# A change to a kernel

A Trainium2 kernel in raw Bass. Each change is traced through the code before it is run; then its result is given, and at the end why.

## The inputs

From the reference program:

~~~python
D_MODEL = 1024
BATCH = 1
SEQ = 256
DEPTH = 1
N_HEADS = 8
HEAD_DIM = 64
ATTN_WIDTH = N_HEADS * HEAD_DIM
CONV_WIDTH = D_MODEL // 2
CONV_KERNEL = 31
MOBA_BLOCK = 256
MOBA_TOPK = 3
Q_CHUNK = 64
D_FF = 4 * D_MODEL
EPS = 1e-6
IN_COLS = 3 * ATTN_WIDTH + 2 * CONV_WIDTH + 2 * D_MODEL
kernel_name = "hybrid_moba_conformer_conv_block"
_drawn_inputs = setup_inputs
def setup_inputs(seed: int = 0) -> dict:
    key = jax.random.key(seed)
    ks = jax.random.split(key, 20)
    n = jax.random.normal
    f = jnp.float32
    return {
        "x": n(ks[0], (BATCH, SEQ, D_MODEL), f),
        "g_mix": 1.0 + 0.02 * n(ks[1], (DEPTH, D_MODEL), f),
        "w_in": n(ks[2], (DEPTH, D_MODEL, IN_COLS), f) * D_MODEL ** -0.5,
        "b_glu": 0.02 * n(ks[3], (DEPTH, 2 * CONV_WIDTH), f),
        "w_dw": n(ks[4], (DEPTH, CONV_KERNEL, CONV_WIDTH), f) * CONV_KERNEL ** -0.5,
        "b_dw": 0.02 * n(ks[5], (DEPTH, CONV_WIDTH), f),
        "ln_g": 1.0 + 0.02 * n(ks[6], (DEPTH, CONV_WIDTH), f),
        "ln_b": 0.02 * n(ks[7], (DEPTH, CONV_WIDTH), f),
        "w_conv_pw": n(ks[8], (DEPTH, CONV_WIDTH, D_MODEL), f) * CONV_WIDTH ** -0.5,
        "b_conv_pw": 0.02 * n(ks[9], (DEPTH, D_MODEL), f),
        "w_attn_up": n(ks[10], (DEPTH, ATTN_WIDTH, D_MODEL), f) * ATTN_WIDTH ** -0.5,
        "w_out": n(ks[11], (DEPTH, D_MODEL, D_MODEL), f) * D_MODEL ** -0.5,
        "g_ffn": 1.0 + 0.02 * n(ks[12], (DEPTH, D_MODEL), f),
        "w_ff1": n(ks[13], (DEPTH, D_MODEL, D_FF), f) * D_MODEL ** -0.5,
        "w_ff2": n(ks[14], (DEPTH, D_FF, D_MODEL), f) * D_FF ** -0.5,
        "g_final": 1.0 + 0.02 * n(ks[15], (D_MODEL,), f),
    }
def setup_inputs(seed=0):
    import zlib
    import numpy as np
    out = dict(_drawn_inputs(seed))
    spreads = {}
    factors = {'g_mix': 6.01,
     'b_glu': 8.0,
     'b_dw': 12.966,
     'ln_g': 26.14,
     'ln_b': 26.5,
     'b_conv_pw': 18.977,
     'g_ffn': 8.832,
     'g_final': 8.102}
    for name, (base, spread) in spreads.items():
        noise = np.random.default_rng([zlib.crc32(name.encode()), seed]).standard_normal(out[name].shape)
        drawn = base * np.exp(spread * noise) if base else spread * noise
        out[name] = __import__('jax').numpy.asarray(drawn.astype(out[name].dtype))
    for name, factor in factors.items():
        out[name] = (out[name] * factor).astype(out[name].dtype)
    return out
~~~

## The kernel

This version passes the check below. Parts that the changes do not touch are left out, as marked.

~~~python
from contextlib import ExitStack
import concourse.bass as bass
from concourse import mybir
P = 128
T = 256
TT = T // P
D = 1024
KD = D // P
HEADS, HD = 8, 64
A = HEADS * HD
C = D // 2
CC = C // P
TAPS = 31
F = 4 * D
W = 512
HK = 4
# ... lines 17 to 19 left out
SLOTS = 4
WARM = 7
AHEAD = 3
AHEAD_LOOP = 2
# ... lines 24 to 26 left out
UG, Q, K, V, GA, GC = 1, 2, 3, 4, 5, 7
U_ATTN = 2 * len(ORDER)
U_CONV = U_ATTN + 2
U_OUT = U_CONV + 2
U_FF = U_OUT + 4
FB = F // W
U_LOOP = U_FF + 2
U_LAST = U_LOOP + 4 * (FB - 1)
# ... lines 35 to 50 stand in the diff
CONV = [(tap, c) for tap in range(1, 10) for c in (0, 1)]
CONV += [(tap, c) for tap in range(1, 10) for c in (2, 3)]
# ... lines 53 to 59 stand in the diff
BF16 = mybir.dt.bfloat16
ALU = mybir.AluOpType
ACT = mybir.ActivationFunctionType
AX = mybir.AxisListType
V_BGLU, V_BDW, V_LNG, V_LNB, V_GFFN = 0, 8, 12, 16, 20
VROWS = 28
DW_ROWS = 112
def conv_share(step):
    first = sum(CONV_AT[m] for m in CONV_AT if m < step)
    return range(first, first + CONV_AT.get(step, 0))
def evacuated(b, t):
    return TT * TAKEN.index(b) + t + 1
# ... lines 72 to 74 left out
def build(nc, x, g_mix, w_in, b_glu, w_dw, b_dw, ln_g, ln_b, w_conv_pw, b_conv_pw,
# ... lines 76 to 98 left out
        b, half = divmod(n, 2)
        col = (ORDER[0] + part) * W + b * W // 2
        return win_v[:, HK * half:HK * half + HK, col:col + W // 2]
    with ExitStack() as ctx:
        def sb(name, shape, dt=F32):
            return ctx.enter_context(nc.sbuf_tensor(name, shape, dt))
        def sem(name):
            return ctx.enter_context(nc.semaphore(name))
        raw = sb("raw", [P, SLOTS, HK, W])
        w_hi = sb("w_hi", [P, SLOTS, HK, W], F32R)
        w_lo = sb("w_lo", [P, SLOTS, HK, W], F32R)
        a_both = sb("a_both", [P, KD, 2, T], F32R)
        a_hi, a_lo = a_both[:, :, 0], a_both[:, :, 1]
# ... lines 112 to 114 left out
        nat = sb("nat", [P, TT, D])
        gates = sb("gates", [P, 2, TT, D])
        v_nat = sb("v_nat", [P, TT, A])
        rstd_row = sb("rstd_row", [P, T])
# ... lines 119 to 121 left out
        PAD = TAPS - 1
        z = sb("z", [P, CC, PAD + T])
        conv = sb("conv", [P, CC, T])
        silu_x = sb("silu_x", [P, CC, T])
        gmix = sb("gmix", [P, KD])
        vec = sb("vec", [P, VROWS])
        dw = sb("dw", [P, TAPS * CC])
# ... lines 129 to 137 left out
        rstd = sb("rstd", [P, 3 + TT, TT])
# ... lines 139 to 145 left out
        psums = sb("psums", [P, PAIRS, 4])
        rinv = sb("rinv", [P, PAIRS, 4])
        root = sb("root", [P, 1])
        gmix_rows = o_t[0:KD, 2, 0:P]
# ... lines 150 to 155 stand in the diff
        hid = nat[:, 0, :].rearrange("p (c t) -> p c t", c=4)
        hid_sq = nat[:, 1, :].rearrange("p (c t) -> p c t", c=4)
# ... lines 158 to 165 stand in the diff
            bank = 2 + p // 2 * 2
            return ps[:, bank:bank + 2, 256 * (p % 2):256 * (p % 2) + 256]
        def early_rows(p, pairs=1):
            return ps[:, 6:8, P * p:P * p + P * pairs]
# ... lines 170 to 173 left out
        def moment_row(m):
            row = ps[:, SB0, m * T:m * T + T].rearrange("p (c t) -> p c t", c=1)
            return row.to_broadcast([P, 2, T])
# ... lines 177 to 198 left out
        gmix_tr = sem("gmix_tr")
        gmix_made = sem("gmix_made")
        zero_made = sem("zero_made")
        tile_done = sem("tile_done")
        block_tile = sem("block_tile")
        vec_full = sem("vec_full")
        dw_full = sem("dw_full")
        bc_full = sem("bc_full")
        hi_made = sem("hi_made")
        lo_made = sem("lo_made")
        used = sem("used")
        const_made = sem("const_made")
        ident_made = sem("ident_made")
        vec_tr = sem("vec_tr")
        dw_tr = sem("dw_tr")
        vec_made = sem("vec_made")
        x_tr = sem("x_tr")
        xt_hi = sem("xt_hi")
        xt_lo = sem("xt_lo")
        sq_made = sem("sq_made")
        ms_made = sem("ms_made")
# ... lines 220 to 226 stand in the diff
        conv_step = sem("conv_step")
        part_first = sem("part_first")
        tap_made = sem("tap_made")
        tap_added = sem("tap_added")
# ... lines 231 to 245 left out
        row_tr = sem("row_tr")
        row_made = sem("row_made")
# ... lines 248 to 344 left out
        def _(pool):
# ... lines 346 to 362 left out
            pool.wait_ge(part_first, CC)
            for i in range(1, TAPS - TAPS_DVE):
                pool.wait_ge(tap_made, CC * i)
                if i > 1:
                    pool.wait_ge(tap_added, 16 * (i - 1))
                nc.gpsimd.dma_start(conv_part, tap_out(i - 1), accum_op=ALU.add).then_inc(tap_added, 16)
# ... lines 369 to 371 left out
        def _(act):
            act.dma_start(gmix_rows, g_mix.rearrange("l (c p) -> (l c) p", p=P)).then_inc(gmix_full, 16)
            for row, v in ((V_BGLU, b_glu), (V_BDW, b_dw), (V_LNG, ln_g), (V_LNB, ln_b), (V_GFFN, g_ffn)):
                rows = v.shape[1] // P
                act.dma_start(o_t[row:row + rows, 0, 0:P], v.rearrange("l (c p) -> (l c) p", p=P)).then_inc(vec_full, 16)
            def high(n):
                act.wait_ge(raw_full[n % SLOTS], raw_count(n))
                if n >= SLOTS:
                    act.wait_ge(used, n - SLOTS + 1)
                part = slice(0, HK) if n > 3 else slice(2, HK)
                nc.scalar.copy(w_hi[:, n % SLOTS, part], raw[:, n % SLOTS, part]).then_inc(hi_made, 1)
            act.wait_ge(zero_made, 1)
            nc.scalar.activation(first_sig[:], zero_b[:, 0:1], ACT.Sigmoid)
# ... lines 385 to 395 stand in the diff
                    nc.scalar.copy(w_hi[:, 0, 1], raw[:, 0, 1]).then_inc(first_hi[1], 1)
                if pair == 1:
                    high(0)
                if pair == 2:
                    act.wait_ge(second_full, 32)
                    nc.scalar.copy(w_hi[:, 1, 0:2], raw[:, 1, 0:2]).then_inc(second_hi, 1)
            high(1)
            act.wait_ge(third_full, 32)
            nc.scalar.copy(w_hi[:, 2, 0:2], raw[:, 2, 0:2]).then_inc(third_hi, 1)
# ... lines 405 to 410 left out
            nc.scalar.copy(w_hi[:, 3, 0:2], raw[:, 3, 0:2]).then_inc(fourth_hi, 1)
            def queries_out():
                act.wait_ge(used, 2 * Q + 2)
                for half in range(2):
                    bank = Q_BANKS[2 * half]
                    nc.scalar.copy(qk_t[:, 0, 2 * half:2 * half + 2], ps[:, bank:bank + 2, T:2 * T]).then_inc(q_cross, 1)
            def take(b, t):
                if t == 0 and b >= V:
# ... lines 419 to 440 stand in the diff
                    bank = K_BANKS[2 * half]
                    nc.scalar.copy(qk_t[:, 1, 2 * half:2 * half + 2], ps[:, bank:bank + 2, T:2 * T]).then_inc(k_cross, 1)
            def exps(p):
                act.wait_ge(nbias_made, p // 2 * 2 + 2)
# ... lines 445 to 447 left out
                for h in range(2):
                    nc.scalar.activation(rows[:, 256 * h:256 * h + 256], late_rows(p)[:, h], ACT.Exp,
                                         bias=nbias[:, p, h:h + 1], scale=q_scale[:, 1:2], accum_out=psums[:, p, h:h + 1])
                for h in range(2):
                    last = nc.scalar.activation(rows[:, 512 + 128 * h:640 + 128 * h], early_rows(p)[:, h], ACT.Exp,
                                                bias=nbias[:, p, 2 + h:3 + h], scale=q_scale[:, 0:1],
# ... lines 454 to 465 left out
            def o_out(group):
                act.wait_ge(tap_added, 16 * 5)
                act.wait_ge(pv_done, group + 1)
                nc.scalar.copy(o_t[:, 2 * group:2 * group + 2], o_group(group)).then_inc(ot_made, 1)
# ... lines 470 to 474 left out
            def tap_products(step):
                for tap in TAPS_ACT.get(step, ()):
                    act.wait_ge(z_made, CC)
                    i = tap - TAPS_DVE
                    for c in range(CC):
                        w = tap * CC + c
                        dst = tap_out(i - 1)[:, c] if i else conv_part[:, c]
                        nc.scalar.activation(dst, z[:, c, tap:tap + T], ACT.Copy,
                                             scale=dw[:, w:w + 1]).then_inc(tap_made if i else part_first, 1)
            def set_bias(col):
                act.wait_ge(bias_full, 16)
                for t in range(TT):
                    act.wait_ge(m_attn, 2 * col + t + 1)
                    nc.scalar.copy(ps[:, 2 * (1 - col) + t], bias_bc[:, col * W:col * W + W]).then_inc(bias_set, 1)
            for n in range(U_LOOP):
# ... lines 490 to 530 stand in the diff
                    high(n + AHEAD + 1)
                    nc.scalar.activation(first_sig[:], zero_b[:, 0:1], ACT.Exp)
                    for p in range(PAIRS - 1):
                        exps(p)
                if n == 2 * GA + 1:
                    take(GA, 0)
                    exps(PAIRS - 1)
                    take(GA, 1)
                    high(n + AHEAD)
# ... lines 540 to 560 left out
                if n == S_SILU:
                    act.wait_ge(o_lo, 1)
                    for c in range(CC):
                        act.wait_ge(zc_made, c // 2 + 1)
                        nc.scalar.activation(o_t[:, c], conv[:, c], ACT.Sigmoid, bias=vec[:, V_LNB + c:V_LNB + c + 1],
                                             scale=vec[:, V_LNG + c:V_LNG + c + 1]).then_inc(silu_sig, 1)
                    for half in range(2):
                        act.wait_ge(silu_made, half + 1)
                        pair = slice(2 * half, 2 * half + 2)
                        nc.scalar.copy(b_hi[:, CC + 2 * half:CC + 2 * half + 2], silu_x[:, pair]).then_inc(cz_hi, 1)
                if n in (U_CONV + 1, U_OUT):
                    col, bank = n - U_CONV - 1, (TB, SB0)[n - U_CONV - 1]
# ... lines 573 to 575 left out
                if n in (U_OUT + 3, U_FF):
                    half = 0 if n == U_OUT + 3 else 1
                    act.wait_ge(h_tr, half + 1)
                    for c in range(4):
                        k = 4 * half + c
                        nc.scalar.activation(b_hi[:, k], chunks(2 - 2 * half)[:, c], ACT.Copy,
                                             scale=vec[:, V_GFFN + k:V_GFFN + k + 1]).then_inc(h_hi, 1)
# ... lines 583 to 600 left out
            for t in range(TT):
                for col in range(2):
                    nc.scalar.activation(ps[:, 2 * t + col], res[:, t, col * W:col * W + W], ACT.Copy,
                                         scale=ms[:, 1, t:t + 1]).then_inc(sums_set, 1)
# ... lines 605 to 626 left out
            def last_root():
                act.wait_ge(sq_made, 2 * TT + 5)
                act.wait_ge(mean_part, 3)
                nc.scalar.activation(root[:], sq_sum[:, 2, 4:5], ACT.Sqrt, bias=sq_sum[:, 1, 3:4],
                                     scale=1.0 / D).then_inc(root_made, 1)
            def scaled_out(t, at):
                act.wait_ge(rstd_made, 3 + t)
                act.wait_ge(y_scaled, 2 + 3 * t)
                nc.scalar.activation(res[:, t, at:D], gates[:, 0, t, at:D], ACT.Copy,
                                     scale=rstd[:, 3 + t, 0:1]).then_inc(out_made_act, 1)
# ... lines 637 to 648 left out
        def _(dve):
            def low(n):
                dve.wait_ge(hi_made, n + 1)
                nc.vector.tensor_tensor(w_lo[:, n % SLOTS], raw[:, n % SLOTS], w_hi[:, n % SLOTS].bitcast(F32),
                                        ALU.subtract).then_inc(lo_made, 1)
            nc.vector.memset(zero_b[:], 0.0).then_inc(zero_made, 1)
            def low_pair(n, pair, made):
                part = slice(2 * pair, 2 * pair + 2)
                nc.vector.tensor_tensor(w_lo[:, n, part], raw[:, n, part], w_hi[:, n, part].bitcast(F32),
                                        ALU.subtract).then_inc(made, 1)
            for part in range(2):
                cols = slice(part * W // 2, (part + 1) * W // 2)
                dve.wait_ge(first_parts[part], 16)
                nc.vector.tensor_copy(w_hi[:, 0, 0, cols], raw[:, 0, 0, cols]).then_inc(first_hi[0], 1)
# ... lines 663 to 669 stand in the diff
                if pair == 0:
                    for k in range(2):
                        dve.wait_ge(first_hi[k], 2 - k)
                        nc.vector.tensor_tensor(w_lo[:, 0, k], raw[:, 0, k], w_hi[:, 0, k].bitcast(F32),
                                                ALU.subtract).then_inc(first_lo, 1)
                if pair == 1:
                    dve.wait_ge(hi_made, 1)
                    low_pair(0, 1, lo_made)
                if pair == 2:
                    dve.wait_ge(second_hi, 1)
                    low_pair(1, 0, second_lo)
                if pair == 3:
                    dve.wait_ge(hi_made, 2)
                    low_pair(1, 1, lo_made)
            dve.wait_ge(third_hi, 1)
            low_pair(2, 0, third_lo)
            dve.wait_ge(hi_made, 3)
# ... lines 687 to 701 stand in the diff
                    nc.vector.scalar_tensor_tensor(out=conv[:, c], in0=z[:, c, tap:tap + T], scalar=dw[:, w:w + 1],
                                                   in1=conv[:, c], op0=ALU.mult, op1=ALU.add).then_inc(conv_step, 1)
            def late_max(group):
                dve.wait_ge(mask_made, 1)
                dve.wait_ge(scored, 2 * group + 2)
                for p in (2 * group, 2 * group + 1):
                    late = late_rows(p)
                    nc.vector.tensor_tensor(late[:, :, P:2 * P], late[:, :, P:2 * P], mask[:], ALU.add).then_inc(masked, 1)
# ... lines 710 to 712 left out
            def early_max():
                dve.wait_ge(scored, PAIRS)
                for group in range(2):
                    rows = early_rows(2 * group, 2)
                    both = mask[:].rearrange("p (h s) k -> p h (s k)", h=1).to_broadcast([P, 2, 2 * P])
                    nc.vector.tensor_tensor(rows, rows, both, ALU.add).then_inc(first_masked, 1)
# ... lines 719 to 726 left out
            def queries_sum():
                for half in range(2):
                    bank = Q_BANKS[2 * half]
                    dve.wait_ge(q_cross, half + 1)
                    part = qk_t[:, 0, 2 * half:2 * half + 2]
                    nc.vector.tensor_tensor(part, ps[:, bank:bank + 2, 0:T], part, ALU.add).then_inc(q_made, 1)
            def keys_sum():
                dve.wait_ge(row_made, 1)
                row = rstd_row[:].rearrange("p (c t) -> p c t", c=1).to_broadcast([P, 2, T])
                for half in range(2):
                    bank = K_BANKS[2 * half]
                    dve.wait_ge(k_cross, half + 1)
                    part = qk_t[:, 1, 2 * half:2 * half + 2]
                    nc.vector.tensor_tensor(part, ps[:, bank:bank + 2, 0:T], part, ALU.add).then_inc(k_sum, 1)
                for half in range(2):
                    dve.wait_ge(k_sum, half + 1)
                    part = qk_t[:, 1, 2 * half:2 * half + 2]
                    nc.vector.tensor_tensor(part, part, row, ALU.mult).then_inc(k_made, 1)
# ... lines 745 to 747 left out
            def tile_products(n, t):
                if t == 0:
                    dve.wait_ge(tile_done, n - U_CONV + 1)
# ... lines 751 to 765 stand in the diff
                    for at, t in ((0, 1), (2, 0)):
                        nc.vector.tensor_scalar(q_neg[:, at:at + 2], rstd[:, 0, t:t + 1].to_broadcast([P, 2]), -SCALE, None,
                                                ALU.mult).then_inc(q_scaled, 1)
                if n == S_SCORES:
# ... lines 770 to 775 left out
                if n == S_PART:
                    dve.wait_ge(tap_added, 16 * (TAPS - TAPS_DVE - 1))
                    dve.wait_ge(conv_step, (TAPS_DVE - 1) * CC)
                    nc.vector.tensor_tensor(conv[:], conv[:], conv_part, ALU.add).then_inc(conv_made, 1)
                if n == S_LN:
                    dve.wait_ge(conv_tr, 1)
                    for t in range(TT):
                        nc.vector.bn_stats(stats[:, t], ps[:, TB + t]).then_inc(ln_chain, 1)
# ... lines 784 to 789 left out
                if n == S_SILU:
                    dve.wait_ge(moments_tr, 1)
                    for half in range(2):
                        pair = slice(2 * half, 2 * half + 2)
# ... lines 794 to 801 left out
                    for half in range(2):
                        dve.wait_ge(silu_sig, 2 * half + 2)
                        dve.wait_ge(silu_lin, 2 * half + 2)
                        pair = slice(2 * half, 2 * half + 2)
                        nc.vector.tensor_tensor(silu_x[:, pair], silu_x[:, pair], o_t[:, pair], ALU.mult).then_inc(silu_made, 1)
                    for half in range(2):
                        pair = slice(2 * half, 2 * half + 2)
# ... lines 809 to 820 left out
                if n in (U_CONV + 1, U_OUT):
                    col, bank = n - U_CONV - 1, (TB, SB0)[n - U_CONV - 1]
                    for t in range(TT):
                        dve.wait_ge(m_hi, 2 * col + t + 1)
                        tok = slice(t * P, t * P + P)
# ... lines 826 to 828 left out
                if n in (U_CONV, U_CONV + 1):
                    col = n - U_CONV
                    dve.wait_ge(m_attn, 2 * col + 2)
                    for t in range(TT):
# ... lines 833 to 837 left out
                        nc.vector.tensor_tensor(part, part, gates[:, 1, t, col * W:col * W + W], ALU.add).then_inc(merged, 1)
# ... lines 839 to 847 left out
                if n in (U_OUT + 2, U_OUT + 3):
                    col = n - U_OUT - 2
                    for t in range(TT):
                        tile_products(n, t)
                        part = res[:, t, col * W:col * W + W]
                        nc.vector.tensor_tensor(part, ps[:, 2 * (1 - col) + t], part, ALU.add).then_inc(res2, 1)
                if n == U_FF:
                    dve.wait_ge(sq_made, 2 * TT)
                    nc.vector.tensor_scalar(ms[:, 1], sq_sum[:, 1, 0:TT], 1.0 / D, EPS, ALU.mult, ALU.add).then_inc(ms_made, 1)
                    dve.wait_ge(ms_made, 3)
                    nc.vector.reciprocal(rsq[:], ms[:, 1]).then_inc(rsq_made, 1)
                if n == S_QSUM:
# ... lines 860 to 869 stand in the diff
                if n == S_SCORES + 1:
                    inverse(3)
                conv_products(n)
                if n == S_SCORES:
                    inverse(2)
                if n == S_OLO:
                    dve.wait_ge(o_hi, 1)
                    nc.vector.tensor_tensor(b_lo[:, 0:CC], o_t[:], b_hi[:, 0:CC].bitcast(F32),
                                            ALU.subtract).then_inc(o_lo, 1)
            def hidden_sum(crosses):
                for half in range(2):
                    pair = slice(2 * half, 2 * half + 2)
                    dve.wait_ge(cross_made, crosses + (half + 1))
                    nc.vector.tensor_tensor(hid[:, pair], ps[:, TB + 2 * half:TB + 2 * half + 2, 0:T], hid[:, pair],
                                            ALU.add).then_inc(sum_made, 1)
            def hidden_square(blocks):
                dve.wait_ge(sum_made, blocks * 2)
                nc.vector.scalar_tensor_tensor(out=hid_sq, in0=hid, scalar=0.0, in1=hid, op0=ALU.max,
                                               op1=ALU.mult).then_inc(square_made, 1)
# ... lines 889 to 943 left out
        def _(pe):
            def transpose(dst, src):
                return nc.tensor.transpose(dst, src, ident[0:src.shape[0], 0:src.shape[0]])
            def products(slot, k, hi, lo, bank, t, start, stop, seeded=False):
                dst = ps[:, bank]
                tok = slice(t * P, t * P + P)
# ... lines 950 to 955 left out
            def unit(n, hi, lo, first, bank, start, stop, between=None, place=HK - 1, tiles=None,
                     seeded=False, free=None):
                weights(n)
                for t in range(TT):
                    if free is not None:
                        pe.wait_ge(evac, free[t])
                    for k in range(HK):
                        last = products(n % SLOTS, k, hi[:, first + k], lo[:, first + k], bank(t), t,
                                        start and k == 0, stop and k == HK - 1, seeded)
                        if tiles is not None and t == 0 and k == HK - 1:
                            last.then_inc(tiles, 1)
                        if t == 0 and k == place and between is not None:
                            between()
                last.then_inc(used, 1)
            pe.wait_ge(zero_made, 1)
            for _ in range(WARM):
# ... lines 972 to 1031 stand in the diff
                        rows = slice(HD * h, HD * h + HD)
                        dst = (late_rows(p) if s else early_rows(p))[:, h]
                        last = nc.tensor.matmul(dst, qk_t[rows, 0, p, s * P:s * P + P],
                                                qk_t[rows, 1, p, 0:keys], start=True, stop=True)
                last.then_inc(scored, 1)
            def probs_transposed(p):
                pe.wait_ge(exp_made, PAIRS)
                pe.wait_ge(norm_made, p + 1)
                for h in range(2):
                    for blk, at in enumerate((512 + P * h, 256 * h, 256 * h + P)):
                        o = 768 * p + (3 * h + blk) * P
                        last = transpose(ps[:, 2 + o // W, o % W:o % W + P], probs_of[p][:, at:at + P])
                return last
            def values(p):
                pe.wait_ge(pt_made, p // 2 + 1)
                for kb in range(2):
                    for h in range(2):
                        head = slice(HD * (2 * p + h), HD * (2 * p + h) + HD)
                        at = 768 * (p % 2) + 3 * h * P + 2 * P * kb
# ... lines 1051 to 1074 stand in the diff
                        nc.tensor.matmul(ps[:, banks[c]], w_hi[:, n % SLOTS, k, cols],
                                         a_both[:, kk].rearrange("p a t -> p (a t)"), start=kk == 0, stop=False)
                    for k in range(HK):
# ... lines 1078 to 1085 stand in the diff
                for t in range(TT):
                    for c in range(CC):
                        last = transpose(ps[:, TB + t, c * P:c * P + P], conv[:, c, t * P:t * P + P])
                last.then_inc(conv_tr, 1)
# ... lines 1090 to 1096 stand in the diff
                    pe.wait_ge(q_made, 2)
                if n == 2:
# ... lines 1099 to 1119 stand in the diff
                    for p in range(PAIRS):
                        scores(p)
                if n == S_PROBS:
                    for group in range(2):
                        probs_transposed(2 * group)
                        probs_transposed(2 * group + 1).then_inc(p_tr, 1)
                if n == S_VALUES:
                    pe.wait_ge(evac, evacuated(V, 1))
# ... lines 1128 to 1130 left out
            def moments_transposed():
                pe.wait_ge(stats_made, 1)
                pe.wait_ge(rstd_made, 2)
# ... lines 1134 to 1252 left out
~~~

## The check

Each version is built for the chip and then run in the instruction-level simulator with its race detector on. The run must end, and the outputs must be finite and agree with the reference within bounds. A version can fail by a data race, a semaphore race, a deadlock, NaN or inf, wrong values, a read of memory that it has not written, or a refusal by the build. The simulator fills memory that was never written with NaN and refuses most reads of bytes that still belong to an earlier tile.

## Change 1, to the kernel above

~~~diff
--- before.py
+++ after.py
@@ -35,16 +35,16 @@
 UNITS = U_LAST + 2
 assert U_LOOP % SLOTS == 0
 S_VEC = 1
-GLU_AT = {2: 0, 4: 1}
-Q_BANKS = (0, 1, 4, 5)
+S_UNITS = 3
+U_BANKS = ((0, 1, 2, 3), (4, 5, 6, 7))
+Q_BANKS = (0, 1, 2, 3)
 S_QSCALE, S_QSUM, S_KSUM = 6, 6, 8
-K_BANKS = (2, 3, 6, 7)
-S_ROW = 3
+K_BANKS = (4, 5, 6, 7)
 S_SCORES, S_PROBS, S_VALUES = 9, 13, 14
 PAIRS = HEADS // 2
 S_OLO = 15
 S_PART = 15
-TAKEN = (0, 1, V, GA, 6, 7, 8)
+TAKEN = (V, GA, 6, 7, 8)
 BLOCK_BANK = {0: 0, 1: 2, V: 0, GA: 0, 6: 0, 7: 0, 8: 6}
 S_LN = 16
 S_SILU = U_ATTN
@@ -53,7 +53,7 @@
 TAPS_ACT = {5: (24,), 6: (25, 26), 7: (27, 28), 8: (29,), 9: (30,)}
 TAPS_DVE = TAPS - sum(len(taps) for taps in TAPS_ACT.values())
 CONV += [(tap, c) for tap in range(10, TAPS_DVE) for c in range(4)]
-CONV_AT = {2: 6, 3: 12, 4: 9, 5: 9, 6: 6, 7: 5, 8: 2, 9: 6, 10: 7, 11: 13, 12: 7, 13: 3, 14: 7}
+CONV_AT = {2: 5, 3: 9, 4: 7, 5: 8, 6: 5, 7: 4, 8: 2, 9: 8, 10: 8, 11: 13, 12: 7, 13: 4, 14: 12}
 assert len(CONV) == sum(CONV_AT.values()) == (TAPS_DVE - 1) * 4
 F32 = mybir.dt.float32
 F32R = mybir.dt.float32r
@@ -150,6 +150,7 @@
         vec_rows = o_t[0:VROWS, 0, 0:P]
         dw_rows = o_t[0:TAPS * CC, 1, 0:P]
         bias_bc = gfin_bc
+        u_t = nat[:].rearrange("p b (c t) -> p b c t", c=4)
         conv_part = silu_x[:]
         probs_of = (nat[:, 0, 0:768], nat[:, 1, 0:768], gates[:, 1, 0, 0:768], gates[:, 1, 1, 0:768])
         probs_t_of = (probs_t[:], qk_t[:].rearrange("p a c t -> p (a c t)")[:, 0:2 * 768])
@@ -158,8 +159,7 @@
         ps = ctx.enter_context(nc.psum_tensor("ps", [P, 8, W], F32))
         TB, SB0 = 4, 6
         def x_chunk(k):
-            bank = (4, 5, 2, 2, 3, 3, 7, 7)[k]
-            return ps[:, bank, k % 2 * T:k % 2 * T + T]
+            return ps[:, 4 + k // 2, k % 2 * T:k % 2 * T + T]
         def tile_chunks(bank, t):
             return ps[:, bank + t, :].rearrange("p (c t) -> p c t", c=4)
         def late_rows(p):
@@ -220,7 +220,9 @@
         rstd_made = sem("rstd_made")
         evac = sem("evac")
         gate_made = sem("gate_made")
-        glu_tr = sem("glu_tr")
+        u_cross = sem("u_cross")
+        u_sum = sem("u_sum")
+        u_scaled = sem("u_scaled")
         glu_sig = sem("glu_sig")
         z_made = sem("z_made")
         conv_first = sem("conv_first")
@@ -385,11 +387,11 @@
             def square_input(t):
                 nc.scalar.activation(nat[:, t], res[:, t], ACT.Square, accum_out=sq_sum[:, 0, t:t + 1]).then_inc(sq_made, 1)
             act.wait_ge(gmix_tr, 1)
-            nc.scalar.copy(gmix[:], ps[:, SB0, 0:KD]).then_inc(gmix_made, 1)
+            nc.scalar.copy(gmix[:], ps[:, 0, 0:KD]).then_inc(gmix_made, 1)
             act.wait_ge(gmix_made, 1)
             for pair in range(4):
                 for k in (2 * pair, 2 * pair + 1):
-                    act.wait_ge(x_tr, 1 if k == 0 else pair + 2)
+                    act.wait_ge(x_tr, pair + 1)
                     nc.scalar.activation(a_hi[:, k], x_chunk(k), ACT.Copy, scale=gmix[:, k:k + 1]).then_inc(xt_hi, 1)
                 if pair == 0:
                     act.wait_ge(first_full, 32)
@@ -419,22 +421,39 @@
                     act.wait_ge(block_tile, b - V + 1)
                 else:
                     act.wait_ge(used, 2 * b + 2)
-                if b == 0:
-                    act.wait_ge(rstd_made, 1)
                 if b == GA:
                     act.wait_ge(tap_added, 16 * 4)
                 if b == GA:
                     dst, fn = gates[:, 0, t, 0:W], ACT.Copy
                 elif b == GA + 1:
                     dst, fn = gates[:, 0, t, W:D], ACT.Copy
-                elif b < 2:
-                    dst, fn = nat[:, t, b * W:b * W + W], ACT.Copy
                 elif b == V:
                     dst, fn = v_nat[:, t], ACT.Copy
                 else:
                     g, col = divmod(b - GA, 2)
                     dst, fn = gates[:, g, t, col * W:col * W + W], ACT.Sigmoid
                 nc.scalar.activation(dst, ps[:, BLOCK_BANK[b] + t], fn, scale=rstd[:, 0, t:t + 1]).then_inc(evac, 1)
+            def units_out(b):
+                act.wait_ge(used, 2 * b + 2)
+                if b == 0:
+                    act.wait_ge(sq_made, TT)
+                for pair in (2, 0):
+                    bank = U_BANKS[b][pair]
+                    nc.scalar.copy(u_t[:, b, pair:pair + 2], ps[:, bank:bank + 2, T:2 * T]).then_inc(u_cross, 1)
+            def units_sigmoid(b):
+                act.wait_ge(u_scaled, 2 * b + 1)
+                act.wait_ge(vec_made, 1)
+                for i in range(2):
+                    c = 2 * b + i
+                    nc.scalar.activation(conv[:, c], u_t[:, b, 2 + i], ACT.Sigmoid,
+                                         bias=vec[:, V_BGLU + CC + c:V_BGLU + CC + c + 1]).then_inc(glu_sig, 1)
+            def first_taps(b):
+                act.wait_ge(vec_made, 2)
+                act.wait_ge(const_made, 4)
+                for c in (2 * b, 2 * b + 1):
+                    act.wait_ge(z_made, c + 1)
+                    nc.scalar.activation(conv[:, c], z[:, c, 0:T], ACT.Identity, scale=dw[:, c:c + 1],
+                                         bias=vec[:, V_BDW + c:V_BDW + c + 1]).then_inc(conv_first, 1)
             def keys_out():
                 act.wait_ge(used, 2 * K + 2)
                 for half in range(2):
@@ -490,41 +509,32 @@
                 if n == U_ATTN + 1:
                     set_bias(0)
                 if n == S_VEC:
-                    take(0, 0)
-                    take(0, 1)
+                    units_out(0)
+                    high(AHEAD)
                     act.wait_ge(vec_tr, 1)
-                    nc.scalar.copy(vec[:], ps[:, SB0, P:P + VROWS]).then_inc(vec_made, 1)
+                    nc.scalar.copy(vec[:], ps[:, 7, 0:VROWS]).then_inc(vec_made, 1)
                     act.wait_ge(dw_tr, 1)
-                    nc.scalar.copy(dw[:], ps[:, SB0 + 1, P:P + TAPS * CC]).then_inc(vec_made, 1)
-                    high(AHEAD)
-                if n and n + AHEAD < U_LOOP + AHEAD_LOOP and n not in GLU_AT and n not in (S_SCORES + 1, S_SCORES + 2, S_SCORES + 3, S_PROBS, S_OLO):
+                    nc.scalar.copy(dw[:], ps[:, 7, P:P + TAPS * CC]).then_inc(vec_made, 1)
+                    act.wait_ge(row_tr, 1)
+                    nc.scalar.copy(rstd_row[:], ps[:, 7, T:2 * T]).then_inc(row_made, 1)
+                if n and n + AHEAD < U_LOOP + AHEAD_LOOP and n not in (S_SCORES + 1, S_SCORES + 2, S_SCORES + 3, S_PROBS, S_OLO):
                     high(n + AHEAD)
-                if n in GLU_AT:
-                    act.wait_ge(vec_made, 1)
-                    for c in (2 * GLU_AT[n], 2 * GLU_AT[n] + 1):
-                        act.wait_ge(glu_tr, c + 1)
-                        nc.scalar.activation(conv[:, c], ps[:, TB + c, T:2 * T], ACT.Sigmoid,
-                                             bias=vec[:, V_BGLU + CC + c:V_BGLU + CC + c + 1]).then_inc(glu_sig, 1)
-                    high(n + AHEAD)
-                    act.wait_ge(vec_made, 2)
-                    act.wait_ge(const_made, 4)
-                    for c in (2 * GLU_AT[n], 2 * GLU_AT[n] + 1):
-                        act.wait_ge(z_made, c + 1)
-                        nc.scalar.activation(conv[:, c], z[:, c, 0:T], ACT.Identity, scale=dw[:, c:c + 1],
-                                             bias=vec[:, V_BDW + c:V_BDW + c + 1]).then_inc(conv_first, 1)
+                if n == S_VEC:
+                    units_sigmoid(0)
+                if n == S_VEC + 1:
+                    first_taps(0)
+                if n == S_UNITS:
+                    units_out(1)
+                if n == S_UNITS + 1:
+                    units_sigmoid(1)
+                    first_taps(1)
                 if n == U_CONV:
                     set_bias(1)
                 tap_products(n)
-                if n == S_ROW:
-                    act.wait_ge(row_tr, 1)
-                    nc.scalar.copy(rstd_row[:], ps[:, SB0, 0:T]).then_inc(row_made, 1)
                 if n == 2 * K + 1:
                     keys_out()
                 elif n == 2 * Q + 1:
                     queries_out()
-                elif n == 3:
-                    take(1, 0)
-                    take(1, 1)
                 if n == S_SCORES:
                     take(V, 0)
                     take(V, 1)
@@ -663,7 +673,7 @@
             dve.wait_ge(gmix_made, 1)
             for pair in range(4):
                 for k in (2 * pair, 2 * pair + 1):
-                    dve.wait_ge(xt_hi, k + 1 if pair == 0 else 2 * pair + 2)
+                    dve.wait_ge(xt_hi, 2 * pair + 2)
                     nc.vector.scalar_tensor_tensor(out=a_lo[:, k], in0=x_chunk(k), scalar=gmix[:, k:k + 1],
                                                    in1=a_hi[:, k].bitcast(F32), op0=ALU.mult,
                                                    op1=ALU.subtract).then_inc(xt_lo, 1)
@@ -687,15 +697,42 @@
             low_pair(2, 1, lo_made)
             dve.wait_ge(sq_made, TT)
             nc.vector.tensor_scalar(ms[:, 0], sq_sum[:, 0, 0:TT], 1.0 / D, EPS, ALU.mult, ALU.add).then_inc(ms_made, 1)
+            def units_sum(b):
+                for i, pair in enumerate((2, 0)):
+                    bank = U_BANKS[b][pair]
+                    part = u_t[:, b, pair:pair + 2]
+                    dve.wait_ge(u_cross, 2 * b + i + 1)
+                    nc.vector.tensor_tensor(part, ps[:, bank:bank + 2, 0:T], part, ALU.add).then_inc(u_sum, 1)
+            def units_scale(b):
+                dve.wait_ge(row_made, 1)
+                row = rstd_row[:].rearrange("p (c t) -> p c t", c=1).to_broadcast([P, 2, T])
+                for i, pair in enumerate((2, 0)):
+                    part = u_t[:, b, pair:pair + 2]
+                    dve.wait_ge(u_sum, 2 * b + i + 1)
+                    nc.vector.tensor_tensor(part, part, row, ALU.mult).then_inc(u_scaled, 1)
+            def gated(b):
+                dve.wait_ge(vec_made, 1)
+                dve.wait_ge(u_scaled, 2 * b + 2)
+                for i in range(2):
+                    c = 2 * b + i
+                    dve.wait_ge(glu_sig, c + 1)
+                    nc.vector.scalar_tensor_tensor(out=z[:, c, PAD:PAD + T], in0=u_t[:, b, i],
+                                                   scalar=vec[:, V_BGLU + c:V_BGLU + c + 1], in1=conv[:, c],
+                                                   op0=ALU.add, op1=ALU.mult).then_inc(z_made, 1)
             dve.wait_ge(fourth_hi, 1)
             low_pair(3, 0, fourth_lo)
+            units_sum(0)
             dve.wait_ge(hi_made, 4)
             low_pair(3, 1, lo_made)
+            units_scale(0)
+            gated(0)
             def conv_products(step):
                 for m in conv_share(step):
                     tap, c = CONV[m]
                     if tap == 1:
+                        dve.wait_ge(vec_made, 2)
                         dve.wait_ge(conv_first, c + 1)
+                        dve.wait_ge(z_made, c // 2 * 2 + 2)
                     else:
                         dve.wait_ge(conv_step, conv_before(m) + 1)
                     w = tap * CC + c
@@ -751,15 +788,9 @@
                 else:
                     dve.wait_ge(used, n + 1)
             for n in range(U_LOOP):
-                if n in GLU_AT:
-                    dve.wait_ge(vec_made, 2)
-                    for c in (2 * GLU_AT[n], 2 * GLU_AT[n] + 1):
-                        dve.wait_ge(glu_sig, c + 1)
-                        nc.vector.scalar_tensor_tensor(out=z[:, c, PAD:PAD + T], in0=ps[:, TB + c, 0:T],
-                                                       scalar=vec[:, V_BGLU + c:V_BGLU + c + 1], in1=conv[:, c],
-                                                       op0=ALU.add, op1=ALU.mult).then_inc(z_made, 1)
-                    dve.wait_ge(z_made, 2 * GLU_AT[n] + 2)
-                    dve.wait_ge(const_made, 4)
+                if n == S_UNITS:
+                    units_sum(1)
+                    units_scale(1)
                 if n == S_QSCALE:
                     dve.wait_ge(rstd_made, 1)
                     nc.vector.tensor_scalar(q_scale[:], rstd[:, 0, 0:TT], SCALE, None, ALU.mult).then_inc(q_scaled, 1)
@@ -860,10 +891,10 @@
                     queries_sum()
                 if n == S_KSUM:
                     keys_sum()
-                if n == S_LN:
-                    low(n + AHEAD - 1)
-                if n and n + AHEAD < U_LOOP + AHEAD_LOOP and n != S_LN - 1:
+                if n and n + AHEAD < U_LOOP + AHEAD_LOOP:
                     low(n + AHEAD)
+                if n == S_UNITS:
+                    gated(1)
                 if n == S_SCORES:
                     inverse(0)
                     inverse(1)
@@ -972,60 +1003,73 @@
                 nc.tensor.matmul(ps[:, 0], zero_b[:, 0:P], zero_b[:], start=True, stop=True)
             pe.wait_ge(ident_made, 1)
             pe.wait_ge(gmix_full, 16)
-            transpose(ps[:, SB0, 0:KD], gmix_rows).then_inc(gmix_tr, 1)
+            transpose(ps[:, 0, 0:KD], gmix_rows).then_inc(gmix_tr, 1)
             for t in range(TT):
                 pe.wait_ge(x_full[t], 16)
                 for k in range(KD):
                     last = transpose(x_chunk(k)[:, t * P:t * P + P], res[:, t, k * P:k * P + P])
-                    if t == TT - 1 and (k == 0 or k % 2 == 1):
+                    if t == TT - 1 and k % 2 == 1:
                         last.then_inc(x_tr, 1)
-            pe.wait_ge(vec_full, 16 * 5)
-            pe.wait_ge(gmix_made, 1)
-            transpose(ps[:, SB0, P:P + VROWS], vec_rows).then_inc(vec_tr, 1)
-            def half_products(n, k, a, start=False):
-                for t in range(TT):
-                    nc.tensor.matmul(ps[:, t], a[:, HK * n + k, t * P:t * P + P], w_hi[:, n, k], start=start, stop=False)
-            def high_products(n, k):
-                half_products(n, k, a_lo)
-                half_products(n, k, a_hi)
-            def low_products(n, k):
-                for t in range(TT):
-                    tok = slice(t * P, t * P + P)
-                    last = nc.tensor.matmul(ps[:, t], a_hi[:, HK * n + k, tok], w_lo[:, n, k], start=False,
-                                            stop=n == 1 and k == HK - 1)
-                return last
+            def high_half(n, c, k, a, at, start=False):
+                nc.tensor.matmul(ps[:, c, at:at + T], w_hi[:, n, k, c * P:c * P + P], a[:, HK * n + k], start=start, stop=False)
+            def high_both(n, c, k):
+                nc.tensor.matmul(ps[:, c], w_hi[:, n, k, c * P:c * P + P],
+                                 a_both[:, HK * n + k].rearrange("p a t -> p (a t)"), start=False, stop=False)
+            def low_half(n, c, k):
+                return nc.tensor.matmul(ps[:, c, 0:T], w_lo[:, n, k, c * P:c * P + P], a_hi[:, HK * n + k], start=False,
+                                        stop=n == 1 and k == HK - 1)
             for k in (0, 1):
+                pe.wait_ge(gmix_made, 1)
                 pe.wait_ge(xt_hi, k + 1)
                 pe.wait_ge(first_hi[k], 2 - k)
-                half_products(0, k, a_hi, start=k == 0)
+                for c in range(CC):
+                    high_half(0, c, k, a_hi, 0, k == 0)
+            for k in (0, 1):
                 pe.wait_ge(xt_lo, k + 1)
-                half_products(0, k, a_lo)
+                for c in range(CC):
+                    high_half(0, c, k, a_lo, T)
             for k in (0, 1):
                 pe.wait_ge(first_lo, k + 1)
-                low_products(0, k)
+                for c in range(CC):
+                    low_half(0, c, k)
             pe.wait_ge(xt_lo, 4)
             pe.wait_ge(hi_made, 1)
             for k in (2, 3):
-                high_products(0, k)
+                for c in range(CC):
+                    high_both(0, c, k)
             pe.wait_ge(lo_made, 1)
             for k in (2, 3):
-                last = low_products(0, k)
+                for c in range(CC):
+                    last = low_half(0, c, k)
             last.then_inc(used, 1)
             pe.wait_ge(xt_lo, 6)
             pe.wait_ge(second_hi, 1)
             for k in (0, 1):
-                high_products(1, k)
+                for c in range(CC):
+                    high_both(1, c, k)
             pe.wait_ge(second_lo, 1)
             for k in (0, 1):
-                low_products(1, k)
+                for c in range(CC):
+                    low_half(1, c, k)
             pe.wait_ge(xt_lo, KD)
             pe.wait_ge(hi_made, 2)
             for k in (2, 3):
-                high_products(1, k)
+                for c in range(CC):
+                    high_both(1, c, k)
             pe.wait_ge(lo_made, 2)
             for k in (2, 3):
-                last = low_products(1, k)
+                for c in range(CC):
+                    last = low_half(1, c, k)
             last.then_inc(used, 1)
+            def vectors_transposed():
+                pe.wait_ge(vec_full, 16 * 5)
+                transpose(ps[:, 7, 0:VROWS], vec_rows).then_inc(vec_tr, 1)
+                pe.wait_ge(dw_full, 16 * 2)
+                transpose(ps[:, 7, P:P + TAPS * CC], dw_rows).then_inc(dw_tr, 1)
+                pe.wait_ge(rstd_made, 1)
+                for t in range(TT):
+                    last = transpose(ps[:, 7, T + t * P:T + t * P + P], rstd[:, 0, t:t + 1].to_broadcast([P, P]))
+                last.then_inc(row_tr, 1)
             def scores(p):
                 for s, keys in ((1, 256), (0, 128)):
                     for h in range(2):
@@ -1051,24 +1095,14 @@
                         last = nc.tensor.matmul(o_pair(p)[HD * h:HD * h + HD, kb * P:T], v_nat[:, kb, head],
                                                 probs_t_of[p // 2][:, at:at + T - kb * P], start=kb == 0, stop=kb == 1)
                 return last
-            def glu_transposed(hb):
-                pe.wait_ge(vec_made, 2)
-                pe.wait_ge(evac, evacuated(hb, 1))
-                if hb == 1:
-                    pe.wait_ge(row_made, 1)
-                for c in (2 * hb, 2 * hb + 1):
-                    for part in range(2):
-                        for t in range(TT):
-                            col = hb * W + part * (W // 2) + c % 2 * P
-                            last = transpose(ps[:, TB + c, part * T + t * P:part * T + t * P + P], nat[:, t, col:col + P])
-                    last.then_inc(glu_tr, 1)
             def turned(n, banks):
                 weights(n)
                 for c in range(CC):
-                    if n == 2 * Q and c == 2:
-                        pe.wait_ge(z_made, 2)
-                    if n == 2 * K and c == 2:
-                        pe.wait_ge(z_made, CC)
+                    if n == 2 and c == 1:
+                        vectors_transposed()
+                    if n == 2 and c == 3:
+                        pe.wait_ge(vec_made, 2)
+                        pe.wait_ge(row_made, 1)
                     cols = slice(c * P, c * P + P)
                     for k in range(HK):
                         kk = HK * (n % 2) + k
@@ -1078,8 +1112,6 @@
                         kk = HK * (n % 2) + k
                         last = nc.tensor.matmul(ps[:, banks[c], 0:T], w_lo[:, n % SLOTS, k, cols], a_hi[:, kk],
                                                 start=False, stop=kk == KD - 1)
-                    if n == 2 * Q and c == 1:
-                        glu_transposed(GLU_AT[n])
                 last.then_inc(used, 1)
             def conv_transposed():
                 pe.wait_ge(conv_made, 1)
@@ -1090,7 +1122,7 @@
             for n in range(1, U_ATTN):
                 b, half = divmod(n, 2)
                 if half == 0 and b in (Q, K):
-                    pe.wait_ge(evac, evacuated(b - Q, 1))
+                    pe.wait_ge(u_sum, 2 * (b - Q) + 2)
                 if n == 2 * GA:
                     pe.wait_ge(k_made, 2)
                 if n == 2 * V:
@@ -1099,21 +1131,14 @@
                     pe.wait_ge(third_lo, 1)
                 if n == 3:
                     pe.wait_ge(fourth_lo, 1)
-                if b in (Q, K):
-                    turned(n, Q_BANKS if b == Q else K_BANKS)
+                if 1 < n <= 2 * K + 1:
+                    turned(n, U_BANKS[1] if b == UG else Q_BANKS if b == Q else K_BANKS)
                 elif n > 1:
                     unit(n, a_hi, a_lo, HK * half, lambda t: BLOCK_BANK[b] + t, half == 0, half == 1,
-                         (lambda: glu_transposed(GLU_AT[n])) if n in GLU_AT else conv_transposed if n == S_LN else None, tiles=block_tile if b >= V and half == 1 else None,
+                         None, tiles=block_tile if b >= V and half == 1 else None,
                          free=[evacuated(b - 1, t) for t in range(TT)] if half == 0 and GA <= b <= GC else None)
-                if n == S_VEC:
-                    pe.wait_ge(dw_full, 16 * 2)
-                    transpose(ps[:, SB0 + 1, P:P + TAPS * CC], dw_rows).then_inc(dw_tr, 1)
-                if n == S_ROW:
-                    pe.wait_ge(rstd_made, 1)
-                    pe.wait_ge(vec_made, 1)
-                    for t in range(TT):
-                        last = transpose(ps[:, SB0, t * P:t * P + P], rstd[:, 0, t:t + 1].to_broadcast([P, P]))
-                    last.then_inc(row_tr, 1)
+                if n == S_LN:
+                    conv_transposed()
                 if n == S_SCORES:
                     pe.wait_ge(k_made, 2)
                     pe.wait_ge(q_made, 2)
~~~

### Trace

1. The hunks in order.
- Constants: `U_BANKS` is new, `Q_BANKS` becomes 0-3, `K_BANKS` 4-7, `TAKEN` drops blocks 0 and 1, `GLU_AT` and `S_ROW` go.
- `CONV_AT` is redistributed.
- `u_t` is a new view of `nat`; `x_chunk(k)` moves to bank `4 + k // 2`.
- Semaphores: `glu_tr` goes; `u_cross`, `u_sum`, `u_scaled` come.
- ACT: `gmix` from bank 0, `x_tr` waits, `units_out`, `units_sigmoid`, `first_taps`, three copies out of bank 7.
- DVE: `xt_hi` waits, `units_sum`, `units_scale`, `gated`, new waits in `conv_products`, `low` on schedule at every n.
- PE: units 0 and 1 turned into banks 0-3, `vectors_transposed` into bank 7, `u_sum` waits, `conv_transposed` after unit `S_LN`.

2. `CONV_AT` sums 5+9+7+8+5+4+2+8+8+13+7+4+12 = 92. `TAPS_DVE` = 31 − 7 = 24, and 23·4 = 92. The assert holds.

3. Bank 0: the warm matmuls, the `gmix` transpose, then `high_half(0, 0, 0, ..., start=True)`. Can that matmul meet the ACT read of `ps[:, 0, 0:KD]`? `pe.wait_ge(gmix_made, 1)` precedes it. Closed.

4. x chunks. `x_tr` increments at t = 1, k = 1, 3, 5, 7, giving 1..4. Pair p lies wholly in bank 4+p, and ACT waits `pair + 1`. DVE waits `xt_hi` 2p+2, so both ACT reads of the bank have finished. No two engines share a bank here.

5. Accumulation in banks 0-3. k = 0 writes columns 0:T with start; the a_lo pass writes T:2T without it. The Trainium skill, PSUM — Partial Sum Buffer, states that a first matmul clears the bits of the whole bank and a later one overwrites where bits are clear. So k = 0 of a_lo overwrites, the rest adds. Every start is issued before any T:2T write. Sums are right. The PE waits `xt_lo` k+1 = 1, 2; DVE makes these after `xt_hi` 2. No cycle.

6. Bank 7. x chunks 6, 7 are read by DVE up to `xt_lo` = 8; PE waits `xt_lo, KD` in unit 1, before any write of banks 4-7 at n = 2. At n = 2, c = 1, `vectors_transposed` issues: vec transpose (`vec_tr`), a wait on `dw_full`, dw transpose (`dw_tr`), a wait on `rstd_made`, two rstd transposes (`row_tr`). All write bank 7, columns 0:28, 128:252, 256:512.

7. ACT at n = 1 runs `act.wait_ge(vec_tr, 1)` then reads `ps[:, 7, 0:VROWS]`. Is this read kept apart from the dw and rstd transposes into bank 7? Between the vec transpose and the dw transpose the PE waits only on `dw_full`; before the rstd transposes only on `rstd_made`. `vec_made` is waited at c = 3, after all four transposes. Likewise the copy of `dw` after `dw_tr` is unordered with the two rstd transposes. In the old code vec, dw and row used banks 6, 7, 6, with `pe.wait_ge(vec_made, 1)` before the row transposes; that wait went with the removed `S_ROW` block. The columns are disjoint, but all 128 partitions are used, and the Trainium skill, PSUM — Partial Sum Buffer, says a TensorE write and a ScalarE read on one bank and quadrant collide even at disjoint columns.

8. Does anything earlier on ACT order the read after all transposes? `units_out(0)` waits `used` 2 and `sq_made` 2; `high(3)` waits `raw_full`. None depends on `dw_tr` or `row_tr`. Does the PE's `rstd_made` wait imply the vec copy? `rstd_made` 1 follows `ms_made` from DVE, which follows `sq_made`; the producer lines are left out, and nothing printed ties them to `vec_made`. The dw transpose is unordered with the vec copy on any reading. The old code has a related case to weigh: the `gmix` copy from bank 6 had `pe.wait_ge(gmix_made, 1)` before the vec transpose into other columns of bank 6, and k = 0, k = 1 shared bank pairs only through distinct banks 4 and 5. The old code thus guarded by bank; the new one drops that guard. This is an unordered bank conflict.

9. Cycle check around `vec_made`. PE at n = 2, c = 3 waits `vec_made` 2 and `row_made` 1. ACT before these: `units_out(0)` (needs `used` 2, given before n = 2), `high(3)`. `weights(2)` is left out; `third_lo` and `hi_made` 3 come from the preamble. `high(AHEAD)` stood after the copies before and now stands earlier. DVE: `units_sum(0)` needs `u_cross` 2, `low_pair(3, 1)` needs `hi_made` 4 from `high(3)`, `units_scale(0)` needs `row_made`; PE n = 2 needs none of them. `gated(0)` needs `glu_sig`, from `units_sigmoid(0)` after `high(4)`, which waits `used` 1. No cycle.

10. n = 3: `units_out(1)` waits `used` 4 after `high(6)` waits `used` 3. DVE n = 3: `units_sum(1)`, `units_scale(1)`, `low(6)`, `gated(1)`. `gated(1)` needs `units_sigmoid(1)` at ACT n = 4, after `high(7)` (`used` 4). PE unit 4 needs `low(4)`, made at DVE n = 1, and `u_sum` 2; unit 6 needs `u_sum` 4 and `low(6)`. Between, ACT n = 3 has no tap products. CONV entries 0-17 use c = 0, 1; steps 2 and 3 cover 0-13, step 4 covers 14-20, whose c = 2, 3 need `first_taps(1)` at ACT n = 4. All satisfiable.

11. Banks 0-3 reuse. `units_out` reads pair 2 then 0; `units_sum` reads bank pair 2 after `u_cross` 1, while ACT is on banks 0-1. Q writes after `u_sum` 2, K after `u_sum` 4. V into banks 0-1 waits `q_made` 2. Block 8 in banks 6-7 and scores follow `k_made` 2. Closed.

12. `nat`. `units_out(0)` waits `sq_made` 2 before overwriting the squares. `probs_of[0]`, `[1]` later overwrite `nat`; ACT `tap_products(5)` waits `z_made` 4 first, after the last `u_t` read. `conv[:, c]`: sigmoid, `gated` read, `first_taps` after `z_made` c+1. The removed DVE `const_made` 4 wait is covered through `conv_first`.

13. `conv_transposed` at n = 16 writes banks 4-5 after unit 16, waiting `conv_made` from DVE n = 15, which now runs after nothing new: `low(18)` at n = 15 follows the `S_PART` add. The readers of banks 4-5 before it are partly left out; the move is later than before.

14. Forecast. No deadlock and no wrong sum was found. The fault met first is in bank 7 at n = 2: the ACT copies of `vec` and `dw` are unordered with the PE's following transposes into the same bank, since the `vec_made` wait comes only at c = 3. The missing order holds on every schedule; the open point is whether the detector flags disjoint columns. The forecast is a data race as a PSUM bank conflict.

Verdict before the run: it fails with a data race (chance of passing: 27 in 100).

### Result

The version failed with a data race.

~~~text
PsumBankConflict: PSUM bank conflict (core 0): Activation READ(ps) and the earlier PE WRITE(ps) both use PSUM bank 7, partitions 0-31, and nothing orders them: the earlier instruction is PE instruction #108 and engine Activation is only synchronized with PE instructions through #105.
Prior Instruction I-1335 :  PE Matmult out=[dt.float32@ps_set+3968:[[4096, 128], [1, 128]]] in=[dt.float32@ident_set:[[128, 128], [1, 128]], dt.float32@rstd_set+1:[[10, 128], [0, 128]]] start_tensor_calc=True stop_tensor_calc=True is_transpose=True tile_size=(128, 128) tile_position=(0, 0)  update:S[row_tr]++1
Current Instruction I-273 : ACT TensorCopy wait:S[vec_tr]>=1 out=[dt.float32@vec_set:[[28, 128], [1, 28]]] in=[dt.float32@ps_set+3584:[[4096, 128], [1, 28]]]  update:S[vec_made]++1
~~~

## Trying a fix

Step 7 found it: PE #108 is the `t` = 1 rstd transpose (`ps_set+3968`, 3584 + 384), and I-273 is the `vec` copy, synchronized only through #105. Waits in `vectors_transposed` can put each copy before the next transpose; the `dw` copy can be given the same.

~~~diff
--- before.py
+++ after.py
@@ -1065,6 +1065,8 @@
                 pe.wait_ge(vec_full, 16 * 5)
                 transpose(ps[:, 7, 0:VROWS], vec_rows).then_inc(vec_tr, 1)
+                pe.wait_ge(vec_made, 1)
                 pe.wait_ge(dw_full, 16 * 2)
                 transpose(ps[:, 7, P:P + TAPS * CC], dw_rows).then_inc(dw_tr, 1)
+                pe.wait_ge(vec_made, 2)
                 pe.wait_ge(rstd_made, 1)
                 for t in range(TT):
~~~

Each ACT copy out of bank 7 now ends before the PE writes that bank again, and `row_made` already guards c = 3. The new waits close no cycle: ACT reaches the copies after `used` 2 and `high(3)`, and needs no later PE work for them. No count changes. The remaining risk is a second fault hidden behind this one, such as the moved `conv_transposed` or `low(18)` at n = 15, whose neighbours are partly left out. Chance of passing: 77 in 100.

The patched version passed the check.

The run confirms that the two `vec_made` waits end the conflict and that nothing hidden behind it fails this check; the patched version was not run on a chip. The patch cures the fault. It gives up the PE issuing the four transposes without waiting for the ACT copies, and leaves the `pe.wait_ge(vec_made, 2)` at c = 3 redundant. No run tested the second wait alone. No further place to mend shows in the printed lines.

## Why change 1 failed

The rule is the one cited in step 7: a TensorE write and a ScalarE read on one bank and quadrant collide even at disjoint columns, with an error status and mostly wrong reads. A chip would be harmed whenever the two overlap (not run).

Before the change `dw` had bank 7, while vec and the row shared bank 6 with `pe.wait_ge(vec_made, 1)` before the row transposes.

The trace in hindsight. Step 7 decided it. The message settles step 14's open point: disjoint columns are flagged. It also settles step 8's doubt: `rstd_made` does not order the `rstd` transposes after the vec copy. The `dw` copy against the `rstd` transposes was never reported by itself; the patched version orders it too. Steps 8 (producer of `rstd_made`), 9 (`weights`) and 13 (readers of banks 4-5) rested partly on left-out lines; the patched version leaves those places unchanged and passed.

To carry over. When a change packs several PE transposes or matmuls into one PSUM bank and 32-partition quadrant, check that each ScalarE or VectorE access there, a read or a write, is ordered against every PE write there: it waits on the PE writes before it, and later PE writes wait on it. Disjoint columns do not separate them; different quadrants or banks do.
